# A change to a kernel

A Trainium2 kernel in raw Bass. Each change is traced through the code before it is run; then its result is given, and at the end why.

## The inputs

From the reference program:

~~~python
D_MODEL = 1024
BATCH = 1
SEQ = 256
DEPTH = 2
HEAD_DIM = 64
ROPE_DIM = HEAD_DIM // 4
ROPE_THETA = 500000.0
NORM_EPS = 1e-6
Q_BLOCK = 128
A_HEADS = D_MODEL // 128
A_WIDTH = A_HEADS * HEAD_DIM
A_PATTERNS = ((128, 1), (512, 4), (2048, 16))
B_WIDTH = D_MODEL - A_WIDTH
B_GROUP = 16
B_GROUPS = B_WIDTH // B_GROUP
B_STATE = 64
DT_MIN = 1e-3
DT_MAX = 1e-1
C_HEADS = D_MODEL // HEAD_DIM
C_NOPE = HEAD_DIM - ROPE_DIM
C_VDIM = HEAD_DIM
C_LATENT = D_MODEL // 4
IDX_HEADS = 8
IDX_DIM = 64
TOPK_MAX = 256
C_SPLITS = (C_HEADS * ROPE_DIM, C_HEADS * C_NOPE, C_LATENT, ROPE_DIM, IDX_HEADS * IDX_DIM, IDX_DIM)
C_IN = sum(C_SPLITS) + IDX_HEADS
FF_DENSE = ((8 * D_MODEL // 3 + 127) // 128) * 128
N_EXPERTS = 8
TOP_K_EXPERTS = 2
FF_EXPERT = 7 * D_MODEL // 2
kernel_name = 'hybrid_dilated_s5_dsa_moe_adaln'
~~~

The reference program's inputs, by name, type and shape:

~~~text
x: float32 [1, 256, 1024]
c: float32 [1, 1024]
w_ada: float32 [2, 1024, 6144]
b_ada: float32 [2, 6144]
g_mix: float32 [2, 1024]
g_ffn: float32 [2, 1024]
g_final: float32 [1024]
e_w_in: float32 [1, 1024, 2048]
e_w_out: float32 [1, 1024, 1024]
s5_a_re: float32 [1, 32, 64]
s5_a_im: float32 [1, 32, 64]
s5_log_dt: float32 [1, 32]
s5_b_re: float32 [1, 32, 64, 16]
s5_b_im: float32 [1, 32, 64, 16]
s5_c_re: float32 [1, 32, 16, 64]
s5_c_im: float32 [1, 32, 16, 64]
s5_d: float32 [1, 32, 16]
s5_w_glu: float32 [1, 512, 512]
s5_b_glu: float32 [1, 512]
ff_w_gate: float32 [1, 1024, 2816]
ff_w_up: float32 [1, 1024, 2816]
ff_w_down: float32 [1, 2816, 1024]
o_w_in: float32 [1, 1024, 1880]
o_w_out: float32 [1, 1024, 1024]
mla_g_kv: float32 [1, 256]
mla_w_uk: float32 [1, 256, 16, 48]
mla_w_uv: float32 [1, 256, 16, 64]
moe_w_router: float32 [1, 1024, 8]
moe_b_router: float32 [1, 8]
moe_w_gate: float32 [1, 8, 1024, 3584]
moe_w_up: float32 [1, 8, 1024, 3584]
moe_w_down: float32 [1, 8, 3584, 1024]
~~~

## The kernel

This version passes the check below. Parts that the changes do not touch are left out, as marked.

~~~python
import numpy as np
from contextlib import ExitStack
import concourse.bass as bass
from concourse import mybir
F32 = mybir.dt.float32
F32R = mybir.dt.float32r
U32 = mybir.dt.uint32
I32 = mybir.dt.int32
ALU = mybir.AluOpType
ACT = mybir.ActivationFunctionType
AX = mybir.AxisListType
P = 128
D = 1024
S = 256
NT = S // P
KD = D // P
EPS = 1e-6
HD = 64
ROPE = HD // 4
# ... lines 20 to 27 left out
LAT = D // 4
# ... lines 29 to 31 left out
FW = 512
# ... lines 33 to 35 left out
E = 8
# ... lines 37 to 39 left out
CHUNK, NB = 1024, 4
NCI = 4
NS0, NS1 = 5, 7
# ... lines 43 to 61 left out
C_HM = C_SIN + NT * HALF
# ... lines 63 to 90 left out
        self.nc, self.base, self.size = nc, base, size
# ... lines 92 to 102 left out
    def wait(self):
        if self.reg is None:
            self.eng.wait_ge(self.sem, self.n)
        else:
            self.eng.wait_ge(self.sem, self.reg * self.per + self.n)
# ... lines 108 to 114 left out
def trunk(nc, A, out):
    ctx = ExitStack()
    with ctx:
# ... lines 118 to 123 left out
        gate_row = sb("gate_row", [P, 2, D])
# ... lines 125 to 128 left out
        mod_a = sb("mod_a", [P, 2, KD])
        mod_b = sb("mod_b", [P, 2, KD])
        stat = sb("stat", [P, 32])
        eps = sb("eps", [P, 1])
# ... lines 133 to 139 left out
        AT_UT, AT_ADA, AT_WIDE, AT_WORK = 0, KD * S, KD * S + 6 * D, KD * S + 6 * D + 2 * SLOT
        WORK = 9600
        base = (nc.sbuf_base + 31) // 32 * 32
        arena = sb("arena", [P, AT_WORK + WORK])
        at = Places(nc, base, AT_WORK + WORK).at
        uT = at("uT", AT_UT, [P, KD, S])
# ... lines 146 to 149 left out
        w_hi = at("w_hi", AT_WIDE, [P, NB, CHUNK], F32R)
        w_lo = at("w_lo", AT_WIDE + NB * CHUNK, [P, NB, CHUNK], F32R)
        ps = [ctx.enter_context(nc.psum_tensor(f"ps{i}", [P, 512], F32)) for i in range(8)]
# ... lines 153 to 175 left out
        flat_uT = uT[:, :, :].rearrange("p a b -> p (a b)")
        rope_buf = work[:, WORK - 256:WORK].rearrange("p (a h d) -> p a h d", a=2, h=C_HEADS)
        W0 = Region(work, WORK - 256)
        hn = W0.take(NT, D)
# ... lines 180 to 188 left out
        WA = Region(ada, 6 * D)
# ... lines 190 to 193 left out
        catT = WA.take(KD, S)
# ... lines 195 to 224 left out
        x_in = sem("x_in")
# ... lines 226 to 236 left out
        late_in = sem("late_in")
        fill = [sem(f"slot{i}_filled") for i in range(NS1)]
        weights_used = sem("weights_used")
        ada_done = sem("ada_done")
        part_ready = sem("part_ready")
        hi_ready, lo_ready, chunk_done = sem("hi_ready"), sem("lo_ready"), sem("chunk_done")
        dve_steps, act_steps, pool_steps = sem("dve_steps"), sem("act_steps"), sem("pool_steps")
        c_ready = sem("c_ready")
        mod_summed = sem("mod_summed")
        mod_ready = sem("mod_ready")
        gate_ready = sem("gate_ready")
        h_ready = sem("h_ready")
        rms_ready = sem("rms_ready")
        hn_ready = sem("hn_ready")
        hnT_done = sem("hnT_done")
        uT_ready = sem("uT_ready")
        mix_out_done = sem("mix_out_done")
        out_stored = sem("out_stored")
        tables_ready = sem("tables_ready")
        y_final = sem("y_final")
# ... lines 257 to 268 left out
        router_done = sem("router_done")
# ... lines 270 to 279 left out
        x_hi_ready = sem("x_hi_ready")
        x_ready = sem("x_ready")
        midT_hi_ready = sem("midT_hi_ready")
        experts_done = sem("experts_done")
# ... lines 284 to 288 left out
        scatter_added = sem("scatter_added")
        eps_ready = sem("eps_ready")
        final_steps = sem("final_steps")
        stat_ready = sem("stat_ready")
        W1 = Region(work, WORK - 256)
        q_tok = W1.take(NT, C_HEADS, HD)
        ctxT = q_tok.rearrange("p t h d -> p (t h d)").rearrange("p (k s) -> p k s", k=KD)
        AT_X = AT_WORK + W1.at
        kcat = W1.take(NT, C_HEADS, HD)
        ckvT = W1.take(2, S)
        qiT = W1.take(4, S)
        kiT = W1.take(S)
        score = W1.take(KW)
        assert W1.at >= NT * D + 2 * KD * S
        x_hi = at("x_hi", AT_X, [P, KD, S], F32R)
        x_lo = at("x_lo", AT_X + KD * S, [P, KD, S], F32R)
        ckr = W1.take(NT, LAT + ROPE)
        q_i = W1.take(NT, IH, HD)
        k_iw = W1.take(NT, 2 * HD + IH)
        selneg = W1.take(KW)
        kr_t = W1.take(ROPE)
        top8 = W1.take(NT, 8)
        parts1 = ada[:, 0:4 * 512].rearrange("p (i n) -> p i n", i=4)
        parts2 = kcat.rearrange("p t h d -> p (t h d)")[:, 0:2 * 512].rearrange("p (i n) -> p i n", i=2)
        WA1 = Region(ada, 6 * D)
        qT1 = WA1.take(8, S)
        kT1 = WA1.take(8, S)
        v1 = WA1.take(NT, D)
        W2 = Region(work, WORK, NT * D + 2 * KD * S)
# ... lines 318 to 347 left out
        final_y = hn
# ... lines 349 to 366 left out
        n_item = [0]
# ... lines 368 to 373 left out
        def ada_item(layer, sec, half):
            a = sec * D + half * 512
            got = item(w_ada[layer, :, a:a + 512], KD, 512, "ada")
            ada_items.append((got, (layer * 6 + sec) * KD + half * 4))
        def e_in_item(i):
            return item(A["e_w_in"][0, :, i * 512:(i + 1) * 512], KD, 512, "weights")
        HALVES = [(sec, half) for sec in (0, 1, 3, 4, 2, 5) for half in range(2)]
        for sec, half in HALVES[:4]:
# ... lines 382 to 385 left out
        for sec, half in HALVES[4:]:
            ada_item(0, sec, half)
        e_out = [item(A["e_w_out"][0, :, i * 512:(i + 1) * 512], KD, 512, "weights") for i in range(2)]
        def ff_pieces(kind, b, slot, n=FW):
            if kind in ("gate", "up"):
# ... lines 391 to 403 stand in the diff
        ff_chunks1 = users["split"]
        ff_chunk = {k: NCI * j for j, k in enumerate(FFK)}
# ... lines 406 to 413 left out
        for sec, half in HALVES[2:4]:
            ada_item(1, sec, half)
        o_cols = [(0, 256), (256, 384), (640, 384), (1024, 272), (1296, 512), (1808, 72)]
        o_in = [item(A["o_w_in"][0, :, a:a + n], KD, n, "split") for a, n in o_cols]
# ... lines 418 to 423 left out
        for sec, half in ((2, 0), (2, 1), (3, 0), (3, 1), (4, 0), (4, 1), (5, 0), (5, 1)):
            ada_item(1, sec, half)
        o_out = [item(A["o_w_out"][0, :, i * 512:(i + 1) * 512], KD, 512, "weights") for i in range(2)]
# ... lines 427 to 449 left out
        out_tok = out.rearrange("o (t p) d -> p (o t) d", p=P)
# ... lines 451 to 494 left out
        def _(sp):
# ... lines 496 to 557 left out
            sp.wait_ge(tables_ready, 1)
            with sp.If(sp.value_load(job_tab[0:1, 2 * E:2 * E + 1], min_val=0, max_val=E) > 0):
                with sp.Fori(0, E) as e:
                    n_e = sp.value_load(job_tab[0:1, bass.ds(e, 1)], min_val=0, max_val=S)
                    with sp.If(n_e > OVER):
                        job = sp.value_load(job_tab[0:1, bass.ds(e + E, 1)], min_val=E, max_val=2 * E)
# ... lines 564 to 572 stand in the diff
            par = lambda i: s5_p[:, i, :]
            def mul(o, a, b):
                step.wait()
                return step(nc.gpsimd.tensor_tensor(o, a, b, ALU.mult))
            def add(o, a, b):
                step.wait()
# ... lines 579 to 635 left out
            pool.wait_ge(h_ready, 12)
            pool.dma_start(gate_row[:, 0, :], A["g_final"].unsqueeze(0).broadcast_to([P, D])).then_inc(late_in, 16)
        @block.tensor
        def _(pe):
            mm = nc.tensor.matmul
# ... lines 641 to 647 stand in the diff
                mm(o, xh, wl, start=False, stop=False)
                return mm(o, xl, wh, start=False, stop=stop)
            def tr(o, i):
                n = i.shape[0]
                return nc.tensor.transpose(o, i, ident[0:n, 0:n])
# ... lines 653 to 661 left out
            def matvec(i, bank):
                (ap, got), row = ada_items[i]
                arrived(got)
                for k in range(KD):
                    j = 32 * (k % 4)
                    w = mm(ps[bank][j:j + 32, :], c_col[:, k:k + 1].broadcast_to([P, 32]), ap[:, k, :],
                           start=k < 4, stop=False, tile_position=(0, j))
                    if k == 0:
                        release(w)
                for q in range(4):
                    j = 32 * q
                    w = mm(ps[bank][j:j + 32, q * P:(q + 1) * P], ident[0:BROWS, row + q:row + q + 1].broadcast_to([BROWS, 32]),
                           bias_rows[0:BROWS, :], start=False, stop=True, tile_position=(0, j))
                w.then_inc(ada_done, 1)
            def columns_of(i, part, bank, c):
                pe.wait_ge(part_ready, i + 1)
                for q in range(4):
                    w = mm(ps[bank][:, c + q:c + q + 1], part[:, q * P:(q + 1) * P], sel_col, start=True, stop=True)
                return w
# ... lines 681 to 712 stand in the diff
                for t in range(NT):
# ... lines 714 to 744 left out
            pe.wait_ge(eps_ready, 1)
            mm(ps[6][:, 0:G_S5], row_one, row_dt, start=True, stop=True).then_inc(dt_ready, 1)
            pe.wait_ge(cols_ready, 1)
            pe.wait_ge(bias_in, 16)
            pe.wait_ge(consts_in, 16)
# ... lines 750 to 756 stand in the diff
            matvec(3, 7)
            columns_of(2, parts0[:, 2, :], 4, 8)
            columns_of(3, parts0[:, 3, :], 4, 12).then_inc(mod_summed, 1)
            pe.wait_ge(part_ready, 4)
            s5_transposes()
            pe.wait_ge(uT_ready, 8)
            def s_proj(c):
                ap, got = e_in[3]
# ... lines 765 to 867 left out
            for pair in range(A_HEADS // 2):
# ... lines 869 to 876 left out
                for hh in (a, a + 1):
# ... lines 878 to 880 left out
                    else:
                        pe.wait_ge(part_ready, 4 + hh)
# ... lines 883 to 911 stand in the diff
                    for j, k in enumerate(ks):
                        w = mm3(o, xh(k, t), xl(k, t), rhs(w_hi, c, j), rhs(w_lo, c, j),
                                first and j == 0, final and j == len(ks) - 1)
                w.then_inc(chunk_done, 1)
            def halves(n):
# ... lines 917 to 928 stand in the diff
                    for i in range(n // P):
                        w = tr(ps[2 + t][:, i * P:(i + 1) * P], mid[:, t, i * P:(i + 1) * P])
# ... lines 931 to 950 left out
            def ff_block(i, first, n=FW):
# ... lines 952 to 955 left out
                ff_T(u0)
# ... lines 957 to 988 stand in the diff
                for k in range(2):
# ... lines 990 to 1058 left out
            for pair in range(C_HEADS // 2):
# ... lines 1060 to 1068 left out
                ada_step(pair)
# ... lines 1070 to 1086 stand in the diff
            mm(ps[5][:, E:2 * E], tri, member(1), start=True, stop=False)
            mm(ps[5][:, E:2 * E], ones, member(0), start=False, stop=True)
            mm(ps[5][:, 2 * E:3 * E], ones, member(0), start=True, stop=False)
            mm(ps[5][:, 2 * E:3 * E], ones, member(1), start=False, stop=True).then_inc(pos_done, 1)
# ... lines 1091 to 1110 left out
                def project(kind, b, bank):
                    for c in range(NCI):
                        chunk_mm(chunks(kind, b) + c, c, [ps[bank][:, :]], eh, el, (2 * c, 2 * c + 1), halves(512), 512,
                                 c == 0, c == NCI - 1)
# ... lines 1115 to 1177 left out
        def _(act):
# ... lines 1179 to 1224 left out
            def s5_weights():
                for i, (dst, scale) in enumerate(((s5_bT[:, 0], 1.0), (s5_bT[:, 1], 1.0), (s5_cT[:, 0], 1.0),
                                                  (s5_cT[:, 1], -1.0), (s5_cT[:, 2], -1.0))):
                    bank = ps[(5, 6, 7, 7, 4)[i]]
                    act.wait_ge(s5_padT, (1, 2, 3, 3, 4)[i])
                    fn(dst, bank[:, :].rearrange("p (t q) -> p t q", t=4), ACT.Copy, scale=scale).then_inc(s5_wT_ready, 1)
            def part_out(i, part, bank, summed=0):
                act.wait_ge(ada_done, i + 1)
                if summed:
                    act.wait_ge(mod_summed, summed)
                fn(part, ps[bank][:, :], ACT.Copy).then_inc(part_ready, 1)
# ... lines 1236 to 1267 stand in the diff
                w = w_hi[0:n, c, 0:src.free_size()]
                fn(w, src, ACT.Copy).then_inc(hi_ready, 1)
            def arrived(slot, value):
                act.wait_ge(fill[slot], value)
# ... lines 1272 to 1291 left out
            def probsT_out(n):
# ... lines 1293 to 1295 left out
                fn(pT[:, n % 2, :], ps[2 + n % 2][:, 0:KW], ACT.Copy).then_inc(pT_ready, 1)
            norm_stats(0)
            for i in range(2):
                part_out(i, parts0[:, i, :], 4 + i)
# ... lines 1300 to 1306 stand in the diff
                act.wait_ge(proj_done, 1 + i)
                fn(s_inT[:, 2 * i:2 * i + 2, :], ps[2 + i][:, :].rearrange("p (c s) -> p c s", c=2), ACT.Copy).then_inc(vs_ready, 1)
# ... lines 1309 to 1364 left out
            def ff_block(i, w=FW):
# ... lines 1366 to 1369 left out
                item_high(q + NCI, *v("down"), moe_chunk)
# ... lines 1371 to 1392 stand in the diff
                if j in (1, 2):
                    act.wait_ge(chunk_done, proj_end(j))
                    for t in range(NT):
                        fn(q_tok[:, t, 8 * j - 8:8 * j, ROPE:], heads(ps[2 * j + t][:, 0:384], 8), ACT.Copy).then_inc(nope_done, 1)
# ... lines 1397 to 1400 left out
                if j == 4:
                    act.wait_ge(chunk_done, proj_end(j))
                    for t in range(NT):
                        fn(q_i[:, t, :, ROPE:], heads(ps[t][:, :], 8)[:, :, ROPE:], ACT.Copy).then_inc(nope_done, 1)
            for j in range(6):
                q, (slot, value, _) = o_in[j][1][2], o_in[j][1]
                chunk = ff_chunk_of(o_cols[j][1])
# ... lines 1408 to 1421 stand in the diff
                act.wait_ge(kv_done, i + 1)
                fn(kcat[:, t, 8 * half:8 * half + 8, ROPE:], heads(ps[4 + i][:, 0:384], 8), ACT.Copy).then_inc(kn_ready, 1)
            for i in range(2):
                act.wait_ge(idxT_done, i + 1)
                fn(qiT[:, 2 * i:2 * i + 2, :], ps[4 + i][:, :].rearrange("p (c s) -> p c s", c=2), ACT.Copy).then_inc(idxT_ready, 1)
# ... lines 1427 to 1438 left out
            for pair in range(C_HEADS // 2):
# ... lines 1440 to 1449 left out
                    exps(n + 3, True)
# ... lines 1451 to 1458 stand in the diff
            UF = FB * NT
            def slots_in(g):
                for i in range(2):
                    act.wait_ge(gather_done, g * 2 + (i + 1))
                    for k in range(4 * i, 4 * i + 4):
                        w = fn(x_e[:, k, :], ps[6 + i][:, (k % 4) * P:(k % 4 + 1) * P], ACT.Identity, scale=mod_a[:, 1, k:k + 1],
                               bias=mod_b[:, 1, k:k + 1])
# ... lines 1466 to 1530 left out
        def _(dve):
# ... lines 1532 to 1534 left out
            def chained(ins):
                step(ins)
                step.wait()
            V.memset(row_one, 1.0)
            V.memset(eps[:, :], EPS).then_inc(eps_ready, 1)
            def columns(i, layer, summed, bank):
                dve.wait_ge(mod_summed, summed)
                m = ps[bank][:, 0:2 * KD].rearrange("p (a k) -> p a k", a=2)
                step(V.tensor_copy(mod_b[:, i, :], m[:, 0, :]))
                V.scalar_tensor_tensor(mod_a[:, i, :], m[:, 1, :], 1.0, g_col[:, 2 * i + layer, :], ALU.add,
                                       ALU.mult).then_inc(mod_ready, 1)
            def low(q, c, src, n=P):
                dve.wait_ge(hi_ready, q + 1)
                f = src.free_size()
                V.tensor_tensor(w_lo[0:n, c, 0:f], src, w_hi[0:n, c, 0:f].bitcast(F32), ALU.subtract).then_inc(lo_ready, 1)
# ... lines 1550 to 1575 stand in the diff
                step(V.tensor_tensor(a, x1, cos(t, n), ALU.mult))
# ... lines 1577 to 1595 left out
            def weights_sum(n, l1):
# ... lines 1597 to 1599 left out
                if not l1:
                    for t in range(NT):
                        x = sm[:, q, KOFF[t]:KOFF[t] + KEYS[t]]
                        c = cst[:, C_CNT + KOFF[t]:C_CNT + KOFF[t] + KEYS[t]]
                        step(V.tensor_tensor_reduce(out=x, in0=x, in1=c, scale=1.0, scalar=0.0, op0=ALU.mult, op1=ALU.add,
# ... lines 1605 to 1623 stand in the diff
            chained(V.tensor_tensor(par(ANG), par(LI), par(DT), ALU.mult))
            V.tensor_scalar(par(KK), par(ANG), 1 / (2 * np.pi), ROUND, ALU.mult, ALU.add).then_inc(s5_x, 1)
# ... lines 1626 to 1640 left out
            def level(n):
# ... lines 1642 to 1650 left out
                chained(V.tensor_tensor(c1, c0, er, ALU.mult))
# ... lines 1652 to 1658 stand in the diff
                w = V.tensor_tensor(s1, s1, t, ALU.add)
# ... lines 1660 to 1670 left out
            for o, a, b, c, d, last_op in ((FR, NR, LR, AI, LI, ALU.add), (FI, AI, LR, NR, LI, ALU.subtract)):
# ... lines 1672 to 1677 left out
                else:
# ... lines 1679 to 1685 stand in the diff
                dve.wait_ge(nope_done, i + 1)
# ... lines 1687 to 1727 left out
            for pair in range(A_HEADS // 2):
# ... lines 1729 to 1734 left out
                for c in ((), (0, 1), (2, 3), ())[pair]:
# ... lines 1736 to 1738 left out
                    chained(V.reciprocal(t, t))
# ... lines 1740 to 1750 stand in the diff
                for t in range(NT):
# ... lines 1752 to 1770 left out
            mids((FB - 1) * NT, ff_last["down"][2], FL)
# ... lines 1772 to 1780 stand in the diff
                if j == 0:
                    for t in range(NT):
                        dve.wait_ge(chunk_done, proj_end(0))
# ... lines 1784 to 1790 left out
            for j in range(6):
                q, slot = o_in[j][1][2], o_in[j][1][0]
                chunk = ff_chunk_of(o_cols[j][1])
# ... lines 1794 to 1806 stand in the diff
                kk = k_iw[:, t, :]
# ... lines 1808 to 1854 left out
            for pair in range(C_HEADS // 2):
# ... lines 1856 to 1858 left out
                if pair + 1 < C_HEADS // 2:
                    mask_max(n + 2, selneg)
# ... lines 1861 to 1871 stand in the diff
            step(V.memset(possel[:, :, E:E + 1], -1.0))
            step(V.memset(comb[:, :, E:E + 1], 0.0))
            step.wait()
# ... lines 1875 to 1992 left out
            def scattered(job, t, half, bank):
                dve.wait_ge(scatter_done, job * 4 + (2 * t + half + 1))
                y = h[:, t, half * 512:(half + 1) * 512]
                V.tensor_tensor(y, y, ps[bank][:, :], ALU.add).then_inc(scatter_added, 1)
# ... lines 1997 to 2018 left out
            n_jobs = n_over + E
            for half in range(2):
# ... lines 2021 to 2037 stand in the diff
        "s5_log_dt", "s5_b_re", "s5_b_im", "s5_c_re", "s5_c_im", "s5_d", "s5_w_glu", "s5_b_glu",
# ... lines 2039 to 2056 left out
~~~

## The check

Each version is built for the chip and then run in the instruction-level simulator with its race detector on. The run must end, and the outputs must be finite and agree with the reference within bounds. A version can fail by a data race, a semaphore race, a deadlock, NaN or inf, wrong values, a read of memory that it has not written, or a refusal by the build. The simulator fills memory that was never written with NaN and refuses most reads of bytes that still belong to an earlier tile.

## Change 1, to the kernel above

~~~diff
--- before.py
+++ after.py
@@ -391,13 +391,14 @@
                 return [(block_ap(slot, KD, n), kp(A["ff_w_" + kind][0])[:, :, bass.ds(b * FW, n)])]
             return [(block_ap(slot, n // P, D), kp(A["ff_w_down"][0, bass.ds(b * FW, n), :]))]
         FFK = ("gate", "down", "up")
-        ff_slot = {k: (n_item[0] + j) % NS0 for j, k in enumerate(("gate", "up", "down"))}
-        n_item[0] += 3
+        ff_slot = {k: (n_item[0] + j) % NS0 for k, j in (("gate", 0), ("up", 1), ("down", 3))}
+        n_item[0] += 2
         def ff_static(kinds, b, n=FW):
             return {k: push(ff_slot[k], ff_pieces(k, b, ff_slot[k], n), "split") for k in kinds}
         ff_first = ff_static(("gate", "up"), 0)
-        for sec, half in HALVES[:2]:
-            ada_item(1, sec, half)
+        ada_item(1, *HALVES[0])
+        n_item[0] += 1
+        ada_item(1, *HALVES[1])
         static_before = list(stream)
         ff_fill1 = {k: fills[ff_slot[k]] for k in FFK}
         ff_last1 = {k: last[ff_slot[k]] for k in FFK}
@@ -564,9 +565,10 @@
                         for m in range(NI):
                             moe_wait(m, job)
                             moe_load(m, e)
-            sp.wait_ge(y_final, 2)
-            sp.dma_start(out_tok, final_y).then_inc(out_stored, 16)
-            sp.wait_ge(out_stored, 16)
+            for t in range(NT):
+                sp.wait_ge(y_final, t + 1)
+                sp.dma_start(out_tok[:, t, :], final_y[:, t, :]).then_inc(out_stored, 16)
+            sp.wait_ge(out_stored, 16 * NT)
         @block.gpsimd
         def _(pool):
             step = Steps(pool, pool_steps)
@@ -641,7 +643,7 @@
             pending = [False]
             def release(w):
                 if pending[0]:
-                    w.then_inc(weights_used, 1)
+                    w.then_inc(weights_used, int(pending[0]))
                     pending[0] = False
             def mm3(o, xh, xl, wh, wl, start, stop):
                 mm(o, xh, wh, start=start, stop=False)
@@ -681,32 +683,22 @@
             def gate_of(i, part, bank):
                 pe.wait_ge(part_ready, i + 1)
                 mm(ps[bank][:, :], sel_col.broadcast_to([P, P]), part, start=True, stop=True).then_inc(mod_summed, 1)
-            def norm(n):
+            def norm(n, t, base=0):
+                pe.wait_ge(hn_ready, NT * n + t + 1)
+                for k in range(KD):
+                    w = tr(ps[base + 2 * t + k // 4][:, (k % 4) * P:(k % 4 + 1) * P], hn[:, t, k * P:(k + 1) * P])
+                    if k % 4 == 3:
+                        w.then_inc(hnT_done, 1)
+            def norm_first():
                 for t in range(NT):
-                    pe.wait_ge(hn_ready, NT * n + t + 1)
+                    pe.wait_ge(hn_ready, t + 1)
                     for k in range(KD):
                         c = (k % 2) * S + t * P
                         w = tr(ps[k // 2][:, c:c + P], hn[:, t, k * P:(k + 1) * P])
-                        if t == 0 and k == 0:
-                            release(w)
                         if t == NT - 1 and k % 2:
                             w.then_inc(hnT_done, 1)
             def arrived(got):
                 pe.wait_ge(fill[got[0]], got[1])
-            def project(w_item, n, banks, xT, waits=(), last_sem=None):
-                ap, got = w_item
-                arrived(got)
-                for t in range(NT):
-                    if waits:
-                        pe.wait_ge(*waits[t])
-                    for k in range(KD):
-                        w = mm(ps[banks[t]][:, 0:n], xT[:, k, t * P:(t + 1) * P], ap[:, k, 0:n],
-                               start=k == 0, stop=k == KD - 1)
-                        if t == 0 and k == 0 and pending[0]:
-                            w.then_inc(weights_used, 1)
-                            pending[0] = False
-                    w.then_inc(last_sem, 1)
-                pending[0] = True
             def scores_pair(n, qT_, kT_, pair, first=False):
                 if not first:
                     pe.wait_ge(max_ready, n)
@@ -750,7 +742,7 @@
             matvec(0, 4)
             matvec(1, 5)
             columns_of(0, parts0[:, 0, :], 4, 0)
-            norm(0)
+            norm_first()
             pe.wait_ge(s5_dt, 1)
             matvec(2, 6)
             columns_of(1, parts0[:, 1, :], 4, 4)
@@ -883,29 +875,33 @@
                     matvec(4 + hh, 6)
                     if hh == a and pair:
                         ada_step(a - 1)
-            def e_out_part(n, ks):
+            def e_out_part(n, t, ks):
                 ap, got = e_out[n]
                 arrived(got)
-                for t in range(NT):
-                    for k in ks:
-                        w = mm(ps[2 * n + t][:, :], catT[:, k, t * P:(t + 1) * P], ap[:, k, :], start=k == 4, stop=k == 3)
-                        if t == 0 and k == ks[0]:
-                            release(w)
-                    if 3 in ks:
-                        w.then_inc(mix_out_done, 1)
+                for k in ks:
+                    w = mm(ps[2 * n + t][:, :], catT[:, k, t * P:(t + 1) * P], ap[:, k, :], start=k == 4, stop=k == 3)
+                    if k == ks[0]:
+                        release(w)
+                if 3 in ks:
+                    w.then_inc(mix_out_done, 1)
             ada_step(A_HEADS - 2)
             pe.wait_ge(max_ready, A_HEADS)
             pe.wait_ge(glu_ready, 4)
-            e_out_part(0, (4, 5, 6, 7))
+            for t in range(NT):
+                e_out_part(0, t, (4, 5, 6, 7))
             weigh_pair(A_HEADS - 2, v_tok, A_HEADS // 2 - 1, 0)
             ada_step(A_HEADS - 1)
-            e_out_part(1, (4, 5, 6, 7))
+            for t in range(NT):
+                e_out_part(1, t, (4, 5, 6, 7))
             pe.wait_ge(cat_ready, 4)
-            e_out_part(0, (0, 1, 2, 3))
-            pending[0] = True
-            e_out_part(1, (0, 1, 2, 3))
-            pending[0] = True
-            norm(1)
+            pe.wait_ge(gate_ready, 4)
+            e_out_part(0, 0, (0, 1, 2, 3))
+            e_out_part(1, 0, (0, 1, 2, 3))
+            e_out_part(0, 1, (0, 1, 2, 3))
+            norm(1, 0, 4)
+            e_out_part(1, 1, (0, 1, 2, 3))
+            pending[0] = 2
+            matvec(12, 2)
             def chunk_mm(q, c, outs, xh, xl, ks, rhs, n, first, final, signal=True):
                 pe.wait_ge(lo_ready, q + 1)
                 for t, o in enumerate(outs):
@@ -917,12 +913,21 @@
                 return lambda buf, c, j: buf[:, c, j * n:(j + 1) * n]
             xh = lambda k, t: x_hi[:, k, t * P:(t + 1) * P]
             xl = lambda k, t: x_lo[:, k, t * P:(t + 1) * P]
-            def rows(q, banks, n, chunks, norm_n=None):
+            def rows(q, banks, n, chunks):
                 for c in chunks:
-                    if norm_n is not None:
-                        pe.wait_ge(x_ready, KD * norm_n + 2 * c + 2)
                     chunk_mm(q + c, c, [ps[i][:, 0:n] for i in banks], xh, xl, (2 * c, 2 * c + 1), halves(n), n,
                              c == 0, c == NCI - 1)
+            def rows_of(q, bank, n, t, norm_n):
+                for c in range(NCI):
+                    pe.wait_ge(lo_ready, q + c + 1)
+                    if c % 2 == 0:
+                        pe.wait_ge(x_ready, 4 * (norm_n - 1) + 2 * t + c // 2 + 1)
+                    for j in range(2):
+                        k = 2 * c + j
+                        w = mm3(ps[bank][:, 0:n], xh(k, t), xl(k, t), halves(n)(w_hi, c, j), halves(n)(w_lo, c, j),
+                                k == 0, k == KD - 1)
+                    if t == NT - 1:
+                        w.then_inc(chunk_done, 1)
             def ff_T(u0, n=FW):
                 for t in range(NT):
                     pe.wait_ge(mid_ready, u0 + t + 1)
@@ -957,32 +962,40 @@
                 rows(q, (0, 1), n, (2, 3))
                 ff_down(q + NCI, u0, first)
                 rows(q + 2 * NCI, (2, 3), n, range(NCI))
-            rows(ff_first["gate"][2], (0, 1), FW, range(NCI), 0)
+            rows_of(ff_first["gate"][2], 0, FW, 0, 1)
+            norm(1, 1, 4)
+            rows_of(ff_first["gate"][2], 1, FW, 1, 1)
+            matvec(13, 6)
+            pe.wait_ge(part_ready, 13)
             rows(ff_first["up"][2], (2, 3), FW, range(NCI))
+            pe.wait_ge(part_ready, 14)
             ff_block(0, True)
             with pe.Fori(1, FB - 2) as i:
                 ff_block(i, False)
             ff_block(FB - 2, False, FL)
             pe.wait_ge(silu_done, FB * NT)
-            matvec(12, 0)
-            matvec(13, 1)
+            matvec(14, 0)
+            matvec(15, 1)
             ff_T((FB - 1) * NT, FL)
             ff_down_last(ff_last["down"][2], (FB - 1) * NT)
-            pe.wait_ge(part_ready, 14)
-            matvec(14, 0)
-            matvec(15, 1)
-            pe.wait_ge(h_ready, 8)
+            pe.wait_ge(part_ready, 16)
             for i in range(4):
-                w = columns_of(12 + i, parts1[:, i, :], 4, 4 * i)
+                w = columns_of(12 + i, parts1[:, i, :], 2, 4 * i)
             w.then_inc(mod_summed, 1)
-            norm(2)
-            pe.wait_ge(mod_ready, 3)
+            norm(2, 0, 4)
+            norm(2, 1, 4)
             for j, banks in enumerate(((0, 1), (2, 3), (4, 5), (6, 7), (0, 1), (2, 3))):
                 if j == 4:
                     pe.wait_ge(rope_done, 6)
                 if j == 5:
                     pe.wait_ge(nope_done, 6)
-                rows(o_in[j][1][2], banks, o_cols[j][1], range(NCI), 1 if j == 0 else None)
+                if j == 0:
+                    for t in range(NT):
+                        rows_of(o_in[0][1][2], banks[t], o_cols[0][1], t, 2)
+                else:
+                    if j == 1:
+                        pe.wait_ge(mod_ready, 3)
+                    rows(o_in[j][1][2], banks, o_cols[j][1], range(NCI))
             pe.wait_ge(nope_done, 8)
             for t in range(NT):
                 pe.wait_ge(ckv_ready, t + 1)
@@ -1070,17 +1083,30 @@
                 probsT(n + 1)
             weigh_pair(A_HEADS + C_HEADS - 2, v1, C_HEADS // 2 - 1, 4)
             pe.wait_ge(cat_ready, 12)
-            for n in range(2):
-                project(o_out[n], 512, (4 + 2 * n, 5 + 2 * n), ctxT, (), mix_out_done)
-            norm(3)
-            pe.wait_ge(uT_ready, 32)
-            pe.wait_ge(late_in, 16 * 2)
-            for t in range(NT):
+            def o_out_part(n, t):
+                ap, got = o_out[n]
+                arrived(got)
+                for k in range(KD):
+                    w = mm(ps[4 + 2 * n + t][:, :], ctxT[:, k, t * P:(t + 1) * P], ap[:, k, :], start=k == 0, stop=k == KD - 1)
+                w.then_inc(mix_out_done, 1)
+            def router(t):
+                pe.wait_ge(uT_ready, 40 + KD * (t + 1))
                 for k in range(KD):
                     w = mm(ps[4][:, t * E:(t + 1) * E], uT[:, k, t * P:(t + 1) * P], w_r[:, k, :],
                            start=k == 0, stop=k == KD - 1)
                     release(w)
-            w.then_inc(router_done, 1)
+                return w
+            pe.wait_ge(gate_ready, 6)
+            o_out_part(0, 0)
+            o_out_part(1, 0)
+            o_out_part(0, 1)
+            norm(3, 0)
+            o_out_part(1, 1)
+            pending[0] = 2
+            norm(3, 1)
+            pe.wait_ge(late_in, 16 * 2)
+            router(0)
+            router(1).then_inc(router_done, 1)
             pe.wait_ge(member_ready, 1)
             member = lambda t: rt[:, t, 16:24]
             mm(ps[5][:, 0:E], tri, member(0), start=True, stop=True)
@@ -1236,32 +1262,42 @@
             def gate_out(row, half, bank, summed):
                 act.wait_ge(mod_summed, summed)
                 fn(gate_row[:, row, half * 512:(half + 1) * 512], ps[bank][:, :], ACT.Copy).then_inc(gate_ready, 1)
-            def rms(src, junk, width, n):
+            def rms(src, junk, width, t):
+                step(fn(junk, src, ACT.Square, accum_out=stat[:, t:t + 1]))
+                step.wait()
+                fn(stat[:, 2 + t:3 + t], stat[:, t:t + 1], ACT.Sqrt, bias=eps[:, 0:1], scale=1.0 / width).then_inc(rms_ready, 1)
+            def roots():
+                fn(stat[:, 30:31], eps[:, 0:1], ACT.Sqrt)
+            def norm_stats(n):
                 for t in range(NT):
-                    w = fn(junk(t), src(t), ACT.Square, accum_out=stat[:, t:t + 1])
-                    step(w)
-                step.wait()
-                fn(stat[:, 2:4], stat[:, 0:2], ACT.Sqrt, bias=eps[:, 0:1], scale=1.0 / width).then_inc(rms_ready, 1)
-            def norm_stats(n):
-                if n == 0:
-                    act.wait_ge(x_in, 16)
-                elif n < 4:
-                    act.wait_ge(h_ready, 4 * n)
-                else:
-                    act.wait_ge(experts_done, 1)
-                act.wait_ge(eps_ready, 1)
-                rms(lambda t: h[:, t, :], lambda t: hn[:, t, :], D, n)
-            def norm_out(n):
+                    if n == 0:
+                        act.wait_ge(x_in, 16)
+                    elif n < 4:
+                        act.wait_ge(h_ready, 4 * (n - 1) + 2 * t + 2)
+                    else:
+                        act.wait_ge(experts_done, t + 1)
+                    if n:
+                        act.wait_ge(hn_ready, NT * n - NT + t + 1)
+                    rms(h[:, t, :], hn[:, t, :], D, t)
+            def norm_first_out():
+                act.wait_ge(mod_ready, 1)
+                for k in (0, 1, 4, 5):
+                    act.wait_ge(hnT_done, k // 2 + 1)
+                    fn(uT[:, k, :], ps[k // 2][:, (k % 2) * S:(k % 2 + 1) * S], ACT.Identity, scale=mod_a[:, 0, k:k + 1],
+                       bias=mod_b[:, 0, k:k + 1]).then_inc(uT_ready, 1)
+            def norm_out(n, t, base=0):
                 m = n % 2
                 act.wait_ge(mod_ready, n + 1)
-                for k in (0, 1, 4, 5):
-                    act.wait_ge(hnT_done, 4 * n + k // 2 + 1)
-                    fn(uT[:, k, :], ps[k // 2][:, (k % 2) * S:(k % 2 + 1) * S], ACT.Identity, scale=mod_a[:, m, k:k + 1],
-                       bias=mod_b[:, m, k:k + 1]).then_inc(uT_ready, 1)
-            def norm_hi(n):
-                for k in range(KD):
-                    act.wait_ge(uT_ready, KD * n + k + 1)
-                    fn(x_hi[:, k, :], uT[:, k, :], ACT.Copy).then_inc(x_hi_ready, 1)
+                act.wait_ge(hnT_done, 4 * n + 2 * t + 1)
+                for k in range(4):
+                    fn(uT[:, k, t * P:(t + 1) * P], ps[base + 2 * t][:, k * P:(k + 1) * P], ACT.Identity,
+                       scale=mod_a[:, m, k:k + 1], bias=mod_b[:, m, k:k + 1]).then_inc(uT_ready, 1)
+            def norm_hi(n, t):
+                norm_out(n, t, 4)
+                act.wait_ge(uT_ready, KD * (2 * n + t))
+                for half in range(2):
+                    ks, ts = slice(4 * half, 4 * half + 4), slice(t * P, (t + 1) * P)
+                    fn(x_hi[:, ks, ts], uT[:, ks, ts], ACT.Copy).then_inc(x_hi_ready, 1)
             def high(q, c, src, n=P):
                 if not isinstance(q, int) or q >= NB:
                     act.wait_ge(chunk_done, q + 1 - NB)
@@ -1300,7 +1336,7 @@
             pads()
             for i in range(2, 4):
                 part_out(i, parts0[:, i, :], 4 + i)
-            norm_out(0)
+            norm_first_out()
             s5_weights()
             act.wait_ge(s5_pads, 8)
             for i in range(2):
@@ -1371,22 +1407,26 @@
                 act.wait_ge(chunk_done, q + NCI)
                 silus(i * NT + NT, w)
                 item_high(q + 2 * NCI, *v("up"), ff_chunk_of(w))
-            norm_stats(1)
-            act.wait_ge(h_ready, 4)
             item_high(ff_first["gate"][2], *ff_first["gate"][:2], ff_chunk_of(FW))
-            norm_hi(1)
+            roots()
+            for t in range(NT):
+                act.wait_ge(h_ready, 2 * t + 2)
+                rms(h[:, t, :], hn[:, t, :], D, t)
+                if t:
+                    part_out(12, parts1[:, 0, :], 2)
+                norm_hi(1, t)
+            part_out(13, parts1[:, 1, :], 6)
             item_high(ff_first["up"][2], *ff_first["up"][:2], ff_chunk_of(FW))
             act.wait_ge(chunk_done, NCI)
             silus(0)
             with act.Fori(0, FB - 2) as i:
                 ff_block(i)
             ff_block(FB - 2, FL)
-            part_out(12, parts1[:, 0, :], 0)
-            part_out(13, parts1[:, 1, :], 1)
+            part_out(14, parts1[:, 2, :], 0)
+            part_out(15, parts1[:, 3, :], 1)
             midT_high((FB - 1) * NT, FL)
             item_high(ff_last["down"][2], *ff_last["down"][:2], ff_half_chunk)
-            part_out(14, parts1[:, 2, :], 0)
-            part_out(15, parts1[:, 3, :], 1)
+            roots()
             norm_stats(2)
             proj_end = lambda j: o_in[j][1][2] + NCI
             def evac(j):
@@ -1408,14 +1448,15 @@
                 item_high(q, slot, value, chunk, (0, 1))
                 if j == 0:
                     item_high(q, slot, value, chunk, (2, 3))
-                    norm_hi(2)
+                    for t in range(NT):
+                        norm_hi(2, t)
                 else:
                     evac(j - 1)
                     item_high(q, slot, value, chunk, (2, 3))
             act.wait_ge(nope_done, 10)
-            act.wait_ge(x_ready, 2 * KD)
-            rms(lambda t: ckr[:, t, 0:LAT], lambda t: flat_uT[:, t * LAT:(t + 1) * LAT], LAT, 0)
-            step.wait()
+            act.wait_ge(x_ready, KD)
+            for t in range(NT):
+                rms(ckr[:, t, 0:LAT], flat_uT[:, t * LAT:(t + 1) * LAT], LAT, t)
             act.wait_ge(chunk_done, proj_end(5))
             for i in range(4):
                 t, half = i // 2, i % 2
@@ -1451,8 +1492,11 @@
                 if pair:
                     head_out(n - 1, ctxT, pair - 1)
             head_out(A_HEADS + C_HEADS - 1, ctxT, C_HEADS // 2 - 1)
-            norm_stats(3)
-            norm_out(3)
+            roots()
+            for t in range(NT):
+                act.wait_ge(h_ready, 8 + 2 * t + 2)
+                rms(h[:, t, :], hn[:, t, :], D, t)
+                norm_out(3, t)
             act.wait_ge(gap_ready, 1)
             fn(rt[:, :, 40:41], rt[:, :, 41:42], ACT.Exp).then_inc(gap_exp, 1)
             fn(stat[:, 30:31], eps[:, 0:1], ACT.Silu)
@@ -1550,26 +1594,29 @@
             def item_low(q, slot, chunk, chunks=range(NCI)):
                 for c in chunks:
                     low(q + c, c, *chunk(slot, c))
-            def norm_scale(n, count):
+            def rstd(t, count):
                 dve.wait_ge(rms_ready, count)
-                chained(V.reciprocal(stat[:, 4:6], stat[:, 2:4]))
-                for t in range(NT):
-                    V.tensor_scalar(hn[:, t, :], h[:, t, :], stat[:, 4 + t:5 + t], None, ALU.mult).then_inc(hn_ready, 1)
-            def norm_out(n):
+                return V.reciprocal(stat[:, 4 + t:5 + t], stat[:, 2 + t:3 + t])
+            def norm_scale(n, t, count):
+                chained(rstd(t, count))
+                V.tensor_scalar(hn[:, t, :], h[:, t, :], stat[:, 4 + t:5 + t], None, ALU.mult).then_inc(hn_ready, 1)
+            def norm_first_out():
+                for k in (2, 3, 6, 7):
+                    dve.wait_ge(hnT_done, k // 2 + 1)
+                    V.tensor_scalar(uT[:, k, :], ps[k // 2][:, (k % 2) * S:(k % 2 + 1) * S], mod_a[:, 0, k:k + 1],
+                                    mod_b[:, 0, k:k + 1], ALU.mult, ALU.add).then_inc(uT_ready, 1)
+            def norm_out(n, t, base=0):
                 m = n % 2
-                for k in (2, 3, 6, 7):
-                    dve.wait_ge(hnT_done, 4 * n + k // 2 + 1)
-                    V.tensor_scalar(uT[:, k, :], ps[k // 2][:, (k % 2) * S:(k % 2 + 1) * S], mod_a[:, m, k:k + 1], mod_b[:, m, k:k + 1],
-                                    ALU.mult, ALU.add).then_inc(uT_ready, 1)
-            def norm_split(n):
-                m = n % 2
-                for k in range(KD):
-                    dve.wait_ge(hnT_done, 4 * n + k // 2 + 1)
-                    V.tensor_scalar(uT[:, k, :], ps[k // 2][:, (k % 2) * S:(k % 2 + 1) * S], mod_a[:, m, k:k + 1],
-                                    mod_b[:, m, k:k + 1], ALU.mult, ALU.add).then_inc(uT_ready, 1)
-                for k in range(KD):
-                    dve.wait_ge(x_hi_ready, KD * (n - 1) + k + 1)
-                    V.tensor_tensor(x_lo[:, k, :], uT[:, k, :], x_hi[:, k, :].bitcast(F32), ALU.subtract).then_inc(x_ready, 1)
+                dve.wait_ge(hnT_done, 4 * n + 2 * t + 2)
+                for k in range(4, KD):
+                    V.tensor_scalar(uT[:, k, t * P:(t + 1) * P], ps[base + 2 * t + 1][:, (k - 4) * P:(k - 3) * P],
+                                    mod_a[:, m, k:k + 1], mod_b[:, m, k:k + 1], ALU.mult, ALU.add).then_inc(uT_ready, 1)
+            def norm_split(n, t):
+                norm_out(n, t, 4)
+                for half in range(2):
+                    dve.wait_ge(x_hi_ready, 4 * (n - 1) + 2 * t + half + 1)
+                    ks, ts = slice(4 * half, 4 * half + 4), slice(t * P, (t + 1) * P)
+                    V.tensor_tensor(x_lo[:, ks, ts], uT[:, ks, ts], x_hi[:, ks, ts].bitcast(F32), ALU.subtract).then_inc(x_ready, 1)
             def rope(dst, src, t, n, sem_):
                 x1, x2 = src[:, :, 0:HALF], src[:, :, HALF:ROPE]
                 a, b = rope_buf[:, 0, 0:n, :], rope_buf[:, 1, 0:n, :]
@@ -1605,19 +1652,15 @@
                                                     accum_out=den[:, t:t + 1]))
                     step.wait()
                 V.reciprocal(rden, den).then_inc(rden_ready, 1)
-            def residual(gates, m, base, in0=None, bank=4):
+            def residual(t, gates, m, banks, base=None):
                 dve.wait_ge(gate_ready, gates)
-                for i in range(4):
-                    n, t = i // 2, i % 2
-                    if in0 is None:
-                        dve.wait_ge(mix_out_done, base + i + 1)
-                        y = ps[bank + 2 * n + t][:, :]
-                    else:
-                        y = in0(n, t)
-                    tmp = flat_uT[:, i * 512:(i + 1) * 512]
-                    chained(V.tensor_tensor(tmp, y, gate_row[:, m, n * 512:(n + 1) * 512], ALU.mult))
+                for n in range(2):
+                    if base is not None:
+                        dve.wait_ge(mix_out_done, base + 2 * t + n + 1)
+                    y = ps[banks[n]][:, :]
+                    chained(V.tensor_tensor(y, y, gate_row[:, m, n * 512:(n + 1) * 512], ALU.mult))
                     x = h[:, t, n * 512:(n + 1) * 512]
-                    V.tensor_tensor(x, x, tmp, ALU.add).then_inc(h_ready, 1)
+                    V.tensor_tensor(x, x, y, ALU.add).then_inc(h_ready, 1)
             dve.wait_ge(cols_ready, 1)
             dve.wait_ge(s5_dt, 1)
             step(V.tensor_tensor(par(X1), par(LR), par(DT), ALU.mult))
@@ -1652,7 +1695,7 @@
                 if n == NLEV - 1:
                     columns(0, 0, 1, 4)
                     dve.wait_ge(mod_ready, 1)
-                    norm_out(0)
+                    norm_first_out()
                 chained(V.tensor_tensor(c1, c1, t, ALU.subtract))
                 step(V.tensor_tensor(t, c0, ei, ALU.mult))
                 chained(V.tensor_tensor(s1, s0, er, ALU.mult))
@@ -1679,7 +1722,8 @@
                     w.then_inc(f_ready, 1)
             for n in range(3, 5):
                 level(n)
-            norm_scale(0, 1)
+            for t in range(NT):
+                norm_scale(0, t, t + 1)
             for n in range(5, NLEV):
                 level(n)
             def rope0(i):
@@ -1740,11 +1784,13 @@
                     V.tensor_tensor(catT[:, 4 + c, :], t, s5_y[:, c, :], ALU.mult).then_inc(glu_ready, 1)
                 if pair == 2:
                     columns(1, 0, 5, 7)
-            residual(4, 0, 0, None, 0)
-            norm_scale(1, 2)
-            dve.wait_ge(mod_ready, 2)
             item_low(ff_first["gate"][2], ff_first["gate"][0], ff_chunk_of(FW))
-            norm_split(1)
+            for t in range(NT):
+                residual(t, 4, 0, (t, 2 + t), 0)
+                dve.wait_ge(h_ready, 2 * t + 2)
+                norm_scale(1, t, 3 + t)
+                dve.wait_ge(mod_ready, 2)
+                norm_split(1, t)
             item_low(ff_first["up"][2], ff_first["up"][0], ff_chunk_of(FW))
             def mids(u0, q, w=FW):
                 dve.wait_ge(chunk_done, q)
@@ -1772,9 +1818,12 @@
             midT_low((FB - 1) * NT, FL)
             item_low(ff_last["down"][2], ff_last["down"][0], ff_half_chunk)
             dve.wait_ge(chunk_done, ff_last["down"][2] + NCI)
-            residual(4, 1, 0, lambda n, t: ps[4 + 2 * t + n][:, :])
-            columns(0, 1, 10, 4)
-            norm_scale(2, 3)
+            for t in range(NT):
+                residual(t, 4, 1, (4 + 2 * t, 5 + 2 * t))
+            for t in range(NT):
+                dve.wait_ge(h_ready, 4 + 2 * t + 2)
+                norm_scale(2, t, 5 + t)
+            columns(0, 1, 10, 2)
             dve.wait_ge(mod_ready, 3)
             proj_end = lambda j: o_in[j][1][2] + NCI
             def rope_out(j):
@@ -1794,13 +1843,13 @@
                 item_low(q, slot, chunk, (0, 1))
                 if j == 0:
                     item_low(q, slot, chunk, (2, 3))
-                    norm_split(2)
+                    for t in range(NT):
+                        norm_split(2, t)
                 else:
                     rope_out(j - 1)
                     item_low(q, slot, chunk, (2, 3))
-            dve.wait_ge(rms_ready, 4)
-            chained(V.reciprocal(stat[:, 4:6], stat[:, 2:4]))
-            for t in range(NT):
+            for t in range(NT):
+                chained(rstd(t, 7 + t))
                 V.tensor_scalar(ckr[:, t, 0:LAT], ckr[:, t, 0:LAT], stat[:, 4 + t:5 + t], None, ALU.mult).then_inc(ckv_ready, 1)
             for t in range(NT):
                 dve.wait_ge(chunk_done, proj_end(5))
@@ -1861,11 +1910,12 @@
                     mask_max(n + 3, selneg)
                 if pair == 6:
                     columns(1, 1, 16, 7)
-            residual(6, 0, 4)
-            norm_scale(3, 5)
-            dve.wait_ge(late_in, 16 * 2)
-            dve.wait_ge(mod_ready, 4)
-            norm_out(3)
+            for t in range(NT):
+                residual(t, 6, 0, (4 + t, 6 + t), 4)
+                dve.wait_ge(h_ready, 8 + 2 * t + 2)
+                norm_scale(3, t, 9 + t)
+                dve.wait_ge(mod_ready, 4)
+                norm_out(3, t)
             dve.wait_ge(router_done, 1)
             for t in range(NT):
                 step(V.tensor_tensor(lg[:, t, :], ps[4][:, t * E:(t + 1) * E], b_r[:, :], ALU.add))
@@ -2021,17 +2071,15 @@
                 y_out(n_jobs, half)
             for half in range(2):
                 y_low(n_jobs, half)
-            for half in range(2):
-                scattered(n_jobs, 0, half, 6 + half)
-            for half in range(2):
-                scattered(n_jobs, 1, half, 4 + half)
-            dve.wait_ge(scatter_added, n_jobs * 4 + 4)
-            V.memset(eps[:, :], EPS).then_inc(experts_done, 1)
-            dve.wait_ge(rms_ready, 6)
-            V.reciprocal(stat[:, 4:6], stat[:, 2:4]).then_inc(stat_ready, 1)
-            dve.wait_ge(stat_ready, 1)
+            for t in range(NT):
+                for half in range(2):
+                    scattered(n_jobs, t, half, (6, 4)[t] + half)
+                dve.wait_ge(scatter_added, n_jobs * 4 + 2 * t + 2)
+                V.memset(eps[:, :], EPS).then_inc(experts_done, 1)
             dve.wait_ge(late_in, 16 * 3)
             for t in range(NT):
+                rstd(t, 11 + t).then_inc(stat_ready, 1)
+                dve.wait_ge(stat_ready, t + 1)
                 V.scalar_tensor_tensor(final_y[:, t, :], h[:, t, :], stat[:, 4 + t:5 + t], gate_row[:, 0, :],
                                        ALU.mult, ALU.mult).then_inc(y_final, 1)
 _INS = ["x", "c", "w_ada", "b_ada", "g_mix", "g_ffn", "g_final", "e_w_in", "e_w_out", "s5_a_re", "s5_a_im",
~~~

### Trace

1. Hunks in order.
- `ff_slot`, `n_item`, `ada_item(1, ...)`: weight slots modulo NS0=5; the two layer-1 ada items now sit around the "down" slot.
- SP tail: the output store is split per t on `y_final`; `out_stored` reaches 32.
- PE `release`: increments `weights_used` by `int(pending[0])`.
- PE `norm(n, t, base)`, `norm_first`; `project` removed. Touches hn, ps[base+2t..], `hnT_done`.
- PE `e_out_part(n, t, ks)`, then `norm(1,0,4)`, `matvec(12,2)`, banks 0-5, `weights_used`.
- PE `rows_of`, with `x_ready`, `lo_ready`, `chunk_done`.
- PE layer-1 start: `matvec(13,6)`, `(14,0)`, `(15,1)`, columns in bank 2, `norm(2,t,4)`.
- PE `o_out_part`, `router`: ctxT, ps4-7, hn, uT.
- ACT `rms` per t, `roots`, `norm_stats`, `norm_out`, `norm_hi`; the `eps_ready` wait is dropped.
- ACT layer sequences, including the inline t loops for norms 1 and 3.
- DVE `rstd`, `norm_scale`, `norm_split`, `residual(t, ...)` working in place in PSUM.
- DVE tail: `experts_done` twice, `stat_ready` twice.

2. Slots. With n_item=b, gate takes b, up b+1, down b+3. `n_item[0] += 2` puts the first ada item at b+2; `n_item[0] += 1` skips b+3, and the second takes b+4. Five distinct residues modulo 5. The item helper's own lines are left out, but the numbering is consistent with three skipped places.

3. Release count. Layer 0 formerly set `pending[0] = True` after each second-half `e_out_part`, and the next part or norm released it. Now `e_out_part(1,1)` is followed by `pending[0] = 2`, and `matvec(12, 2)` calls `release(w)` at k=0: +2. `True` still gives 1. Both e_out slots are freed at a matmul issued after their last readers, and the skill's TensorE page says matmuls complete in program order. Closed. In layer 1, `pending[0] = 2` is released by the router's first matmul.

4. The dropped `act.wait_ge(eps_ready, 1)`. Who orders `bias=eps[:, 0:1]` in `norm_stats(0)` after the DVE memset? PE waits `eps_ready` before the `dt_ready` matmul, and an ACT exponential of dt could carry that order if it precedes `norm_stats(0)`. Those ACT lines (1179 to 1224) are left out, so this stays undecided.

5. Layer 0 banks. `e_out_part(n,t)` writes ps[2n+t]. `residual(0, 4, 0, (0, 2), 0)` waits `mix_out_done` 1 and 2, which are (n=0,t=0) and (n=1,t=0), matching PE order. It rewrites ps0 and ps2 while PE writes ps1, then ps4/ps5 in `norm(1,0,4)`, after `hn_ready` 3, which DVE raises after that residual. `matvec(12,2)` therefore follows the reads of ps2. `rows_of(...,0,...,0,1)` writes ps0, also after. ps3 for t=1 is read by `residual(1)` before `hn_ready` 4, which `norm(1,1,4)` waits for before bank 1 is reused. `matvec(13,6)` follows `rows_of` t=1, whose `x_ready` waits of 3 and 4 come after both halves of uT for t=1. Closed.

6. Counts. `x_ready` and `x_hi_ready` rise by 4 per norm: norm 1 needs 1..4, norm 2 needs 5..8; `rows_of` with norm_n=2, t=1, c=2 waits 4+2+1+1=8, and ACT waits `x_ready` KD=8. `uT_ready` is 8 for norm 0, then 16 each: 24, 40, 56; `router(t)` waits 48 and 56. `rms_ready` is two per use: norm 0 1,2; norm 1 3,4; norm 2 5,6; ckr 7,8; norm 3 9,10; final 11,12. The DVE arguments agree. `hn_ready` in `norm_stats(4)` waits 7 and 8, all the writes made.

7. Liveness in layer 0. ACT t=0 ends with `norm_hi(1,0)`; at t=1 it waits `h_ready` 4, from `residual(1)` on DVE after `norm_split(1,0)`, which needs `x_hi_ready` 2 from that ACT pass. PE runs `e_out_part(1,1)` and `matvec(12,2)` before blocking at `rows_of`. `part_out(12)` waits `ada_done` 13, from that matvec. No cycle found.

8. Layer 1 output: do hn and ctxT share bytes? `W0 = Region(work, WORK - 256)`, `hn = W0.take(NT, D)`: work columns 0..2047. `W1 = Region(work, WORK - 256)`, `q_tok = W1.take(NT, C_HEADS, HD)`: 2·16·64 = 2048 columns, again 0..2047. `Region(work, WORK, NT*D + 2*KD*S)` for W2 shows that a start is a third argument, absent for both. `ctxT` is a view of q_tok as (k s), so ctxT[:, k, s] is column 256k+s. hn[:, 0, :] is columns 0..1023, exactly ctxT[:, 0:4, :], for both token halves. They alias fully.

9. Readers of ctxT. PE order is `o_out_part(0, 0)`, `o_out_part(1, 0)`, `o_out_part(0, 1)`, `norm(3, 0)`, `o_out_part(1, 1)`. Each part reads `ctxT[:, k, t * P:(t + 1) * P]` for k=0..7. For t=1, k=0 this is columns 128..255; for k=3, columns 896..1023. All are inside hn[:, 0, :].

10. Writer of hn. `residual(0, 6, 0, (4, 6), 4)` waits `mix_out_done` 5 and 6: met after `o_out_part(1, 0)`, the second part. It brings `h_ready` to 10. ACT waits `8 + 2 * 0 + 2` = 10 and runs `rms(h[:, 0, :], hn[:, 0, :], D, 0)`, a Square whose output goes to hn[:, 0, :]. No wait on `mix_out_done` 7 or 8 stands on the ACT or DVE path to that write. `o_out_part(0, 1)` reads the same columns after the increment to 6, so nothing orders its reads before the Square. This is a write/read race in SBUF between ACT and PE.

11. `o_out_part(1, 1)` is worse in value: PE first waits `hn_ready` 7 in `norm(3, 0)`, so it certainly reads normalised h where ctxT k=0..3 should be. That is an ordered read of wrong, finite data. In the earlier code both `project` calls ended before `mix_out_done` 8, and `h_ready` 12 gated the Square; that gate is what the change removes.

12. Remaining places. Layer 0 reads catT, which lies in ada, not in work, so the same interleaving there does not meet hn. `part_out(12)` writes parts1 in ada only after `matvec(12)`, behind the last catT read. The final `final_y = hn` store per t waits `y_final` t+1, and SP reads only its own t. Closed.

13. Weighing. The ctxT overlap gives an unordered ACT write against the matmuls of `o_out_part(0, 1)` on every schedule, and after it certain wrong inputs to `o_out_part(1, 1)`. The race is met first, when layer 1's output projection runs with the detector on; wrong values would be the later consequence. The eps order is only possible. The forecast is a data race.

Verdict before the run: it fails with a data race (chance of passing: 4 in 100).

### Result

The version failed with a data race.

~~~text
RaceCondition: Single-core race (core 0)
WRITE(work_52) without proper synchronization with prior op READ(work_52) which is PE instruction #2125, but this WRITE is only synchronized with PE instructions through #2124.
Prior Instruction I-2986 :  PE Matmult wait:S[slot1_filled]>=144 out=[dt.float32@ps5_set:[[512, 128], [1, 512]]] in=[dt.float32@ring_set+4096:[[20480, 128], [1, 512]], dt.float32@work_52_set+128:[[9600, 128], [1, 128]]] start_tensor_calc=True stop_tensor_calc=False tile_size=(128, 128) tile_position=(0, 0) 
Current Instruction I-5641 : ACT Activation wait:S[h_ready]>=10 out=[dt.float32@work_52_set:[[9600, 128], [1, 1024]], dt.float32@stat_set:[[32, 128], [1, 1]]] in=[dt.float32@h_set:[[2048, 128], [1, 1024]], 0, 1, 0] func=ActivationFunctionType.Square  update:S[act_steps]++1
~~~

## Trying a fix

Steps 8 to 11 found it: I-5641 squares into `hn[:, 0, :]` after `h_ready` 10, while I-2986 in `o_out_part(0, 1)` reads `ctxT` there. The write needs all four reads first. The tail's second `eps` memset likewise lacks a wait for ACT's `Sqrt` at t=0.

~~~diff
--- before.py
+++ after.py
@@ -1101,6 +1101,6 @@
             o_out_part(1, 0)
             o_out_part(0, 1)
+            o_out_part(1, 1)
             norm(3, 0)
-            o_out_part(1, 1)
             pending[0] = 2
             norm(3, 1)
@@ -1496,4 +1496,5 @@
             for t in range(NT):
                 act.wait_ge(h_ready, 8 + 2 * t + 2)
+                act.wait_ge(mix_out_done, 8)
                 rms(h[:, t, :], hn[:, t, :], D, t)
                 norm_out(3, t)
@@ -2076,4 +2077,5 @@
                     scattered(n_jobs, t, half, (6, 4)[t] + half)
                 dve.wait_ge(scatter_added, n_jobs * 4 + 2 * t + 2)
+                dve.wait_ge(rms_ready, 10 + t)
                 V.memset(eps[:, :], EPS).then_inc(experts_done, 1)
             dve.wait_ge(late_in, 16 * 3)
~~~

`mix_out_done` 8 covers every `ctxT` read before either half of `hn` is written, and PE reaches 8 before it waits for `hn_ready` 7, so no cycle arises. In the tail `rms_ready` 11 needs only `experts_done` 1, and 12 needs `experts_done` 2, so both waits are met and `eps` is rewritten after its reader. The remaining risk is the left-out expert code around the split final norm, which the first run never reached. Chance of passing: 82 in 100.

The patched version passed the check.

The run confirms that with the four reads ahead of the Square, layer 1 and the tail pass; the patched version was not run on a chip. It cures the fault but gives up the overlap of norm 3's first half with the last projection parts. At t=1 the wait for `mix_out_done` 8 repeats what `h_ready` 12 brings. The waits that the patch adds in the tail are for `rms_ready` 10, which DVE had already waited for in norm 3, and 11; 12 is what `rstd` waits for. The `eps` wait is not proven: no run tested it alone. Both memsets store the same `EPS`, so that wait settles an order that the check may demand and not a value that the code changes.

## Why change 1 failed

A write needs an order after every earlier read of the same bytes; this follows from the code and the message. Before the change, ACT waited for `h_ready` 12 before the first Square, which both `project` calls had to precede.

The tail's wait rests on the same rule, applied to `eps`, but no run reported that hazard.

A chip would be affected: the Trainium skill's architecture page calls unsynchronised access to the same memory a real hazard, and in the failing version `o_out_part(1, 1)` reads overwritten columns even in perfect order (not run).

The trace in hindsight. The forecast was right, and steps 8 to 10 decided it; steps 8 to 11 hold. Step 12 is false where it closes the remaining places: step 1 had noted `experts_done` twice, but no step saw that the second memset of `eps` is not ordered after the ACT Sqrt of t=0 that reads it. The patched version makes that memset wait for `rms_ready` 11. The wrong values of step 11 go with the same overlap: the patched version still shares the columns, but `o_out_part(1, 1)` now reads them before they are written. Step 2 rested on the unprinted item helper, and step 4 was left undecided over unprinted ACT lines. The patched version passed with those lines unchanged, so the checker did not object to them.

To carry over. When a phase is split per token tile so that the next norm starts before the last projection parts, compute the columns of the norm's scratch and of the projection's input: views taken from two Regions over one tensor may have been safe only through the old whole-phase wait.
